# PSUM bank assignment and its waits in the routed mixture-of-experts item loop (gate/up products and turned hidden blocks)

A Trainium2 kernel in raw Bass, reviewed for correctness before it was run.

## The reference

~~~python
import math
import jax, jax.numpy as jnp
from jax import lax
import numpy as np
D_MODEL = 1024
BATCH = 1
SEQ = 128
DEPTH = 2
DEC_BATCH = 1
DEC_SEQ = 512
PAST_LEN = 128
GRID_W = 64
HEAD_DIM = 64
H_NA = 6
H_DN = 4
H_DF = 6
W_NA = H_NA * HEAD_DIM
W_DN = H_DN * HEAD_DIM
W_DF = H_DF * HEAD_DIM
DF_QK = HEAD_DIM // 2
WIN_R = 8
WIN_C = 16
QCB = 16
KCB = 32
CONV_K = 5
CHUNK = 64
Q_BLOCK = 128
D_FF = 2816
N_EXPERTS = 8
TOP_K = 2
MOE_FF = 1408
N_DENSE = (DEPTH + 1) // 2
N_MOE = DEPTH // 2
ALPHA = (2 * DEPTH) ** 0.25
BETA_INIT = (8 * DEPTH) ** -0.25
LN_EPS = 1e-5
RMS_EPS = 1e-6
ROPE_BASE = 10000.0
NEG_INF = -1e30
PROJ_SIZES = (W_NA, W_NA, W_NA, 3 * W_DN, W_DN, 2 * H_DN, 2 * H_DN, W_DF, W_DF, W_DF)
P_IN = 3 * W_NA + 4 * W_DN + 4 * H_DN + 3 * W_DF
kernel_name = 'hybrid_natten_deltanet_diffattn_step'
def layer_norm(x, g, b):
    xf = x.astype(jnp.float32)
    mu = jnp.mean(xf, axis=-1, keepdims=True)
    var = jnp.mean(jnp.square(xf - mu), axis=-1, keepdims=True)
    return ((xf - mu) * lax.rsqrt(var + LN_EPS) * g + b).astype(x.dtype)
def rms_norm(x, g):
    xf = x.astype(jnp.float32)
    return (xf * lax.rsqrt(jnp.mean(xf * xf, axis=-1, keepdims=True) + RMS_EPS) * g).astype(x.dtype)
def l2norm(x):
    return x * lax.rsqrt(jnp.sum(x * x, axis=-1, keepdims=True) + RMS_EPS)
def adaln(cond, w, b):
    m = jax.nn.silu(cond) @ w + b
    return [t[:, None, :] for t in jnp.split(m, 6, axis=-1)]
def modulate(x, shift, scale):
    return x * (1.0 + scale) + shift
def split_proj(p):
    B, L, _ = p.shape
    offs, acc = [], 0
    for s in PROJ_SIZES[:-1]:
        acc += s
        offs.append(acc)
    qa, ka, va, qkv_b, gate_b, a_b, b_b, qc, kc, vc = jnp.split(p, offs, axis=-1)
    na = lambda t: t.reshape(B, L, H_NA, HEAD_DIM)
    df = lambda t: t.reshape(B, L, H_DF, 2, DF_QK)
    return (na(qa), na(ka), na(va), qkv_b, gate_b,
            a_b.reshape(B, L, 2, H_DN), b_b.reshape(B, L, 2, H_DN),
            df(qc), df(kc), vc.reshape(B, L, H_DF, HEAD_DIM))
def map_query_blocks(fn, q):
    B, L = q.shape[:2]
    qb = jnp.moveaxis(q.reshape(B, L // Q_BLOCK, Q_BLOCK, *q.shape[2:]), 1, 0)
    out = lax.map(fn, qb)
    return jnp.moveaxis(out, 0, 1).reshape(B, L, *out.shape[3:])
def softmax_attend(qi, k, v):
    s = jnp.einsum('bqhd,bkhd->bhqk', qi, k, preferred_element_type=jnp.float32) * HEAD_DIM ** -0.5
    p = jax.nn.softmax(s, axis=-1).astype(v.dtype)
    return jnp.einsum('bhqk,bkhd->bqhd', p, v)
def diff_lambda(lam_p, layer):
    lam_init = 0.8 - 0.6 * math.exp(-0.3 * layer)
    lp = lam_p.astype(jnp.float32)
    lam = jnp.exp(jnp.sum(lp[0] * lp[1])) - jnp.exp(jnp.sum(lp[2] * lp[3])) + lam_init
    return lam, lam_init
def diff_attend(qi, k, v, lam):
    s = jnp.einsum('bqhid,bkhid->bhiqk', qi, k, preferred_element_type=jnp.float32) * DF_QK ** -0.5
    p = jax.nn.softmax(s, axis=-1)
    a = (p[:, :, 0] - lam * p[:, :, 1]).astype(v.dtype)
    return jnp.einsum('bhqk,bkhd->bqhd', a, v)
def axial_rope(x):
    N, R = x.shape[1], x.shape[-1]
    nf = R // 4
    inv = ROPE_BASE ** (-jnp.arange(nf, dtype=jnp.float32) / nf)
    t = jnp.arange(N)
    pos = jnp.stack([t // GRID_W, t % GRID_W], axis=-1).astype(jnp.float32)
    ang = pos[:, :, None] * inv
    cos, sin = jnp.cos(ang)[:, None], jnp.sin(ang)[:, None]
    xr = x.astype(jnp.float32).reshape(*x.shape[:-1], 2, 2, nf)
    x1, x2 = xr[..., 0, :], xr[..., 1, :]
    out = jnp.stack([x1 * cos - x2 * sin, x1 * sin + x2 * cos], axis=-2)
    return out.reshape(x.shape).astype(x.dtype)
def neighbourhood_attend(q, k, v, kc, vc, rpb):
    B, N, H, Dh = q.shape
    rows = N // GRID_W
    wr = min(WIN_R, rows)
    ncb = GRID_W // QCB
    r = jnp.arange(rows)
    row_idx = jnp.clip(r - wr // 2, 0, rows - wr)[:, None] + jnp.arange(wr)
    ks = jnp.clip(jnp.arange(ncb) * QCB - WIN_C // 2, 0, GRID_W - KCB)
    col_idx = ks[:, None] + jnp.arange(KCB)
    qcol = (jnp.arange(ncb) * QCB)[:, None] + jnp.arange(QCB)
    cs = jnp.clip(qcol - WIN_C // 2, 0, GRID_W - WIN_C)
    kcol = col_idx[:, None, :]
    valid = (kcol >= cs[..., None]) & (kcol < cs[..., None] + WIN_C)
    dr = row_idx - r[:, None] + (WIN_R - 1)
    dc = jnp.clip(kcol - qcol[..., None] + (WIN_C - 1), 0, 2 * WIN_C - 2)
    bias = rpb[:, dr[:, None, None, :, None], dc[None, :, :, None, :]].astype(jnp.float32)
    ri, ci = row_idx[:, :, None, None], col_idx[None, None]
    kb = k.reshape(B, rows, GRID_W, H, Dh)[:, ri, ci]
    vb = v.reshape(B, rows, GRID_W, H, Dh)[:, ri, ci]
    qb = q.reshape(B, rows, ncb, QCB, H, Dh)
    scale = Dh ** -0.5
    s_loc = jnp.einsum('brjqhd,brwjkhd->bhrjqwk', qb, kb, preferred_element_type=jnp.float32) * scale + bias
    s_loc = jnp.where(valid[:, :, None, :], s_loc, NEG_INF)
    s_ctx = jnp.einsum('brjqhd,bmhd->bhrjqm', qb, kc, preferred_element_type=jnp.float32) * scale
    nl = wr * KCB
    s = jnp.concatenate([s_loc.reshape(*s_loc.shape[:5], nl), s_ctx], axis=-1)
    p = jax.nn.softmax(s, axis=-1).astype(v.dtype)
    p_loc = p[..., :nl].reshape(s_loc.shape)
    o = (jnp.einsum('bhrjqwk,brwjkhd->brjqhd', p_loc, vb)
         + jnp.einsum('bhrjqm,bmhd->brjqhd', p[..., nl:], vc))
    return o.reshape(B, N, H * Dh)
def short_conv(x, w):
    return lax.conv_general_dilated(x, w[:, None, :], window_strides=(1,),
                                    padding=[(CONV_K // 2, CONV_K // 2)],
                                    dimension_numbers=('NWC', 'WIO', 'NWC'),
                                    feature_group_count=x.shape[-1])
def gated_delta_chunked(q, k, v, g, beta, s0):
    B, L, H, Dk = q.shape
    Dv = v.shape[-1]
    n = L // CHUNK
    def chunks(t):
        t = t.reshape(B, n, CHUNK, H, *t.shape[3:])
        return jnp.moveaxis(jnp.moveaxis(t, 1, 0), 3, 2)
    q, k, v, g, beta = (chunks(t) for t in (q, k, v, g, beta))
    gc = jnp.cumsum(g, axis=-1)
    idx = jnp.arange(CHUNK)
    incl = idx[:, None] >= idx[None, :]
    strict = idx[:, None] > idx[None, :]
    decay = jnp.exp(jnp.where(incl, gc[..., :, None] - gc[..., None, :], -jnp.inf))
    kb = k * beta[..., None]
    a_mat = jnp.where(strict, jnp.einsum('nbhck,nbhsk->nbhcs', kb, k) * decay, 0.0)
    rhs = jnp.concatenate([v * beta[..., None], kb * jnp.exp(gc)[..., None]], axis=-1)
    sol = lax.linalg.triangular_solve(a_mat, rhs, left_side=True, lower=True, unit_diagonal=True)
    value, k_cum = sol[..., :Dv], sol[..., Dv:]
    attn_q = jnp.einsum('nbhck,nbhsk->nbhcs', q, k) * decay
    q_dec = q * jnp.exp(gc)[..., None]
    k_tail = k * jnp.exp(gc[..., -1:] - gc)[..., None]
    c_dec = jnp.exp(gc[..., -1])
    def step(S, xs):
        qd, kcd, val, aq, kt, cd = xs
        v_new = val - jnp.einsum('bhck,bhkv->bhcv', kcd, S)
        o = jnp.einsum('bhck,bhkv->bhcv', qd, S) + jnp.einsum('bhcs,bhsv->bhcv', aq, v_new)
        S = S * cd[..., None, None] + jnp.einsum('bhck,bhcv->bhkv', kt, v_new)
        return S, o
    S, o = lax.scan(step, s0, (q_dec, k_cum, value, attn_q, k_tail, c_dec))
    o = jnp.moveaxis(jnp.moveaxis(o, 2, 3), 0, 1).reshape(B, L, H, Dv)
    return o, S
def delta_mixer(qkv, gate, a, b, conv_w, a_log, dt_bias, onorm, s0):
    B, L, _ = qkv.shape
    u = jax.nn.silu(short_conv(qkv, conv_w)).astype(jnp.float32)
    q, k, v = jnp.split(u, 3, axis=-1)
    q = l2norm(q.reshape(B, L, H_DN, HEAD_DIM)) * HEAD_DIM ** -0.5
    k = l2norm(k.reshape(B, L, H_DN, HEAD_DIM))
    v = v.reshape(B, L, H_DN, HEAD_DIM)
    g = -jnp.exp(a_log.astype(jnp.float32)) * jax.nn.softplus(a.astype(jnp.float32) + dt_bias.astype(jnp.float32))
    beta = jax.nn.sigmoid(b.astype(jnp.float32))
    s0 = s0.astype(jnp.float32)
    o_f, s_f = gated_delta_chunked(q, k, v, g[:, :, 0], beta[:, :, 0], s0[:, 0])
    rev = lambda t: jnp.flip(t, axis=1)
    o_b, s_b = gated_delta_chunked(rev(q), rev(k), rev(v), rev(g[:, :, 1]), rev(beta[:, :, 1]), s0[:, 1])
    o = o_f + rev(o_b)
    o = rms_norm(o, onorm) * jax.nn.silu(gate.reshape(B, L, H_DN, HEAD_DIM).astype(jnp.float32))
    return o.reshape(B, L, W_DN).astype(qkv.dtype), jnp.stack([s_f, s_b], axis=1)
def context_mixer(h, w_in_l, conv_l, alog_l, dtb_l, onorm_l, lam_l, subln_l, w_out_l, layer):
    B, L, _ = h.shape
    qa, ka, va, qkv_b, gate_b, a_b, b_b, qc, kc, vc = split_proj(h @ w_in_l)
    oa = map_query_blocks(lambda qi: softmax_attend(qi, ka, va), qa)
    s0 = jnp.zeros((B, 2, H_DN, HEAD_DIM, HEAD_DIM), jnp.float32)
    ob, s_dn = delta_mixer(qkv_b, gate_b, a_b, b_b, conv_l, alog_l, dtb_l, onorm_l, s0)
    lam, lam_init = diff_lambda(lam_l, layer)
    oc = map_query_blocks(lambda qi: diff_attend(qi, kc, vc, lam), qc)
    oc = rms_norm(oc, subln_l) * (1.0 - lam_init)
    o = jnp.concatenate([oa.reshape(B, L, W_NA), ob, oc.reshape(B, L, W_DF)], axis=-1) @ w_out_l
    return o, (ka, va, kc.reshape(B, L, H_DF, HEAD_DIM), vc, s_dn.astype(h.dtype))
def latent_mixer(h, ck_na, cv_na, ck_df, cv_df, s_dn, w_in_l, rpb_l, conv_l, alog_l, dtb_l, onorm_l,
                 lam_l, subln_l, w_out_l, layer):
    B, N, _ = h.shape
    Lc = ck_df.shape[1]
    qa, ka, va, qkv_b, gate_b, a_b, b_b, qc, kc, vc = split_proj(h @ w_in_l)
    oa = neighbourhood_attend(qa, ka, va, ck_na, cv_na, rpb_l)
    ob, _ = delta_mixer(qkv_b, gate_b, a_b, b_b, conv_l, alog_l, dtb_l, onorm_l, s_dn)
    qc = axial_rope(qc.reshape(B, N, 2 * H_DF, DF_QK)).reshape(B, N, H_DF, 2, DF_QK)
    kc = axial_rope(kc.reshape(B, N, 2 * H_DF, DF_QK)).reshape(B, N, H_DF, 2, DF_QK)
    k_all = jnp.concatenate([kc, ck_df.reshape(B, Lc, H_DF, 2, DF_QK)], axis=1)
    v_all = jnp.concatenate([vc, cv_df], axis=1)
    lam, lam_init = diff_lambda(lam_l, layer)
    oc = map_query_blocks(lambda qi: diff_attend(qi, k_all, v_all, lam), qc)
    oc = rms_norm(oc, subln_l) * (1.0 - lam_init)
    return jnp.concatenate([oa, ob, oc.reshape(B, N, W_DF)], axis=-1) @ w_out_l
def swiglu(h, wg, wu, wd):
    return (jax.nn.silu(h @ wg) * (h @ wu)) @ wd
def moe_swiglu(h, router_w, router_b, wg, wu, wd):
    B, L, D = h.shape
    t = h.reshape(B * L, D)
    logits = (t @ router_w + router_b).astype(jnp.float32)
    top_v, top_i = lax.top_k(logits, TOP_K)
    w = jax.nn.softmax(top_v, axis=-1)
    gates = jnp.sum(jax.nn.one_hot(top_i, N_EXPERTS, dtype=jnp.float32) * w[..., None], axis=1).astype(t.dtype)
    y = jnp.zeros_like(t)
    for e in range(N_EXPERTS):
        y = y + gates[:, e:e + 1] * swiglu(t, wg[e], wu[e], wd[e])
    return y.reshape(B, L, D)
def setup_inputs(seed: int = 0) -> dict:
    ks = jax.random.split(jax.random.key(seed), 32)
    def nrm(i, shape, scale):
        return jax.random.normal(ks[i], shape, jnp.float32) * scale
    def gain(i, shape):
        return 1.0 + nrm(i, shape, 0.02)
    D = D_MODEL
    s_in = D ** -0.5
    dt = jnp.exp(jax.random.uniform(ks[14], (DEPTH, 2, H_DN), jnp.float32, math.log(1e-3), math.log(1e-1)))
    return {
        'x_prompt': nrm(0, (BATCH, SEQ, D), 1.0),
        'x_sample': nrm(1, (DEC_BATCH, DEC_SEQ, D), 1.0),
        'cache_na_k': nrm(2, (DEC_BATCH, DEPTH, PAST_LEN, H_NA, HEAD_DIM), 1.0),
        'cache_na_v': nrm(3, (DEC_BATCH, DEPTH, PAST_LEN, H_NA, HEAD_DIM), 1.0),
        'cache_df_k': nrm(4, (DEC_BATCH, DEPTH, PAST_LEN, H_DF, HEAD_DIM), 1.0),
        'cache_df_v': nrm(5, (DEC_BATCH, DEPTH, PAST_LEN, H_DF, HEAD_DIM), 1.0),
        'state_dn': nrm(6, (DEC_BATCH, DEPTH, 2, H_DN, HEAD_DIM, HEAD_DIM), 0.2),
        'c': nrm(7, (DEC_BATCH, D), 1.0),
        'c_ctx': nrm(8, (D,), 1.0),
        'ada_w': nrm(9, (DEPTH, D, 6 * D), 0.5 * s_in),
        'ada_b': nrm(10, (DEPTH, 6 * D), 0.02),
        'w_in': nrm(11, (DEPTH, D, P_IN), s_in),
        'conv_dn': nrm(12, (DEPTH, CONV_K, 3 * W_DN), CONV_K ** -0.5),
        'a_log_dn': jnp.log(jax.random.uniform(ks[13], (DEPTH, 2, H_DN), jnp.float32, 1.0, 16.0)),
        'dt_bias_dn': dt + jnp.log(-jnp.expm1(-dt)),
        'onorm_dn': gain(15, (DEPTH, HEAD_DIM)),
        'rpb_na': nrm(16, (DEPTH, H_NA, 2 * WIN_R - 1, 2 * WIN_C - 1), 0.05),
        'lambda_df': nrm(17, (DEPTH, 4, DF_QK), 0.1),
        'subln_df': gain(18, (DEPTH, HEAD_DIM)),
        'w_out': nrm(19, (DEPTH, D, D), s_in * BETA_INIT),
        'ln1_g': gain(20, (DEPTH, D)),
        'ln1_b': nrm(21, (DEPTH, D), 0.02),
        'ln2_g': gain(22, (DEPTH, D)),
        'ln2_b': nrm(23, (DEPTH, D), 0.02),
        'ffn_w_gate': nrm(24, (N_DENSE, D, D_FF), s_in),
        'ffn_w_up': nrm(25, (N_DENSE, D, D_FF), s_in),
        'ffn_w_down': nrm(26, (N_DENSE, D_FF, D), D_FF ** -0.5 * BETA_INIT),
        'router_w': nrm(27, (N_MOE, D, N_EXPERTS), s_in),
        'router_b': nrm(28, (N_MOE, N_EXPERTS), 0.01),
        'moe_w_gate': nrm(29, (N_MOE, N_EXPERTS, D, MOE_FF), s_in),
        'moe_w_up': nrm(30, (N_MOE, N_EXPERTS, D, MOE_FF), s_in),
        'moe_w_down': nrm(31, (N_MOE, N_EXPERTS, MOE_FF, D), MOE_FF ** -0.5 * BETA_INIT),
    }
def reference(x_prompt, x_sample, cache_na_k, cache_na_v, cache_df_k, cache_df_v, state_dn, c,
              c_ctx, ada_w, ada_b, w_in, conv_dn, a_log_dn, dt_bias_dn, onorm_dn, rpb_na, lambda_df,
              subln_df, w_out, ln1_g, ln1_b, ln2_g, ln2_b, ffn_w_gate, ffn_w_up, ffn_w_down,
              router_w, router_b, moe_w_gate, moe_w_up, moe_w_down):
    def channel_mixer(h, layer):
        i = layer // 2
        if layer % 2 == 0:
            return swiglu(h, ffn_w_gate[i], ffn_w_up[i], ffn_w_down[i])
        return moe_swiglu(h, router_w[i], router_b[i], moe_w_gate[i], moe_w_up[i], moe_w_down[i])
    y_prompt = x_prompt
    ctx_tensors = []
    for l in range(DEPTH):
        sh1, sc1, g1, sh2, sc2, g2 = adaln(c_ctx[None, :], ada_w[l], ada_b[l])
        o, tensors = context_mixer(modulate(y_prompt, sh1, sc1), w_in[l], conv_dn[l], a_log_dn[l],
                                   dt_bias_dn[l], onorm_dn[l], lambda_df[l], subln_df[l], w_out[l], l)
        y_prompt = layer_norm(ALPHA * y_prompt + g1 * o, ln1_g[l], ln1_b[l])
        y_prompt = layer_norm(ALPHA * y_prompt + g2 * channel_mixer(modulate(y_prompt, sh2, sc2), l),
                              ln2_g[l], ln2_b[l])
        ctx_tensors.append(tensors)
    new_na_k = jnp.stack([t[0] for t in ctx_tensors], axis=1)
    new_na_v = jnp.stack([t[1] for t in ctx_tensors], axis=1)
    new_df_k = jnp.stack([t[2] for t in ctx_tensors], axis=1)
    new_df_v = jnp.stack([t[3] for t in ctx_tensors], axis=1)
    new_dn_state = jnp.stack([t[4] for t in ctx_tensors], axis=1)
    y_sample = x_sample
    for l in range(DEPTH):
        sh1, sc1, g1, sh2, sc2, g2 = adaln(c, ada_w[l], ada_b[l])
        o = latent_mixer(modulate(y_sample, sh1, sc1), cache_na_k[:, l], cache_na_v[:, l],
                         cache_df_k[:, l], cache_df_v[:, l], state_dn[:, l], w_in[l], rpb_na[l],
                         conv_dn[l], a_log_dn[l], dt_bias_dn[l], onorm_dn[l], lambda_df[l], subln_df[l],
                         w_out[l], l)
        y_sample = layer_norm(ALPHA * y_sample + g1 * o, ln1_g[l], ln1_b[l])
        y_sample = layer_norm(ALPHA * y_sample + g2 * channel_mixer(modulate(y_sample, sh2, sc2), l),
                              ln2_g[l], ln2_b[l])
    return (y_prompt, y_sample, new_na_k, new_na_v, new_df_k, new_df_v, new_dn_state)
_drawn_inputs = setup_inputs
def setup_inputs(seed=0):
    import zlib
    import numpy as np
    out = dict(_drawn_inputs(seed))
    spreads = {}
    factors = {'cache_na_k': 8.0,
     'cache_na_v': 7.747,
     'cache_df_k': 5.517,
     'cache_df_v': 5.072,
     'state_dn': 8.0,
     'onorm_dn': 55.389,
     'rpb_na': 200.0,
     'lambda_df': 22.411,
     'subln_df': 40.39,
     'router_b': 60.593}
    for name, (base, spread) in spreads.items():
        noise = np.random.default_rng([zlib.crc32(name.encode()), seed]).standard_normal(out[name].shape)
        drawn = base * np.exp(spread * noise) if base else spread * noise
        out[name] = __import__('jax').numpy.asarray(drawn.astype(out[name].dtype))
    for name, factor in factors.items():
        out[name] = (out[name] * factor).astype(out[name].dtype)
    return out
~~~

## The kernel before

This version failed with a data race:

~~~text
PsumBankConflict: PSUM bank conflict (core 0): PE WRITE(psum) and the earlier Activation READ(psum) both use PSUM bank 3, partitions 0-31, and nothing orders them: the earlier instruction is Activation instruction #955 and engine PE is only synchronized with Activation instructions through #954. Two engines may not access one 2048-byte PSUM bank within the same 32-partition quadrant at the same time, reads included and whether or not their bytes overlap (here partitions 0-127 on Activation and 0-127 on PE): the bank is one single-ported RAM per partition and the hardware does not arbitrate. On trn2 the NEFF runs to completion and NRT reports TRAINIUM_NC_ERROR_TYPE_PSUM_COLLISION (NRT_EXEC_COMPLETED_WITH_ERR, code 1004), a colliding read can return corrupted data and a colliding Activation or DVE write is mostly dropped; measured for every pairing of a PE write, an Activation read or write and a DVE read or write in one block, clean across quadrants and across banks. Order the two with a semaphore wait, or put them on different banks. (neuron-cc's scheduler fences such pairs, in a pass concourse does not run; Tile serializes the accesses to each PSUM bank.)
Prior Instruction I-24058 : ACT TensorCopy wait:S[moe_hidden_turned]>=1 out=[dt.float32r@stage_rounded_set+16384:[[28420, 128], [1, 128]]] in=[dt.float32@psum_set+1536:[[4096, 128], [1, 128]]]  update:S[act_moe_hidden_high]++1
[cut]
~~~

Parts that the change does not touch are left out, as marked.

~~~python
import math
from contextlib import ExitStack
import numpy as np
import concourse.bass as bass
from concourse import mybir
ALU = mybir.AluOpType
ACT = mybir.ActivationFunctionType
F32 = mybir.dt.float32
U32 = mybir.dt.uint32
F32R = mybir.dt.float32r
AX = mybir.AxisListType
P = 128
D = 1024
KD = D // P
TILES = 5
TOK = TILES * P
HALF = TOK // 2
DEPTH = 2
HD = 64
H_NA, H_DN, H_DF = 6, 4, 6
W_NA, W_DN, W_DF = H_NA * HD, H_DN * HD, H_DF * HD
DFQ = HD // 2
GRID_W, ROWS = 64, 8
WIN_R, WIN_C = 8, 16
CONV_K = 5
UNIT_FF = 1408
UF = UNIT_FF // P
DENSE_UNITS, EXPERTS = 2, 8
TOP_K = 2
ITEMS = (TOP_K * TOK - EXPERTS) // P + EXPERTS
MORE_ITEMS = ITEMS - EXPERTS
GU_LOADS = UF
DN_LOADS = (UF + 1) // 2
ITEM_LOADS = GU_LOADS + DN_LOADS
M_SLOTS, M_HI = 6, 4
M_AHEAD = M_HI - 1
POOL_LOW = (2, 5, 8, 11, 14)
ALPHA = (2 * DEPTH) ** 0.25
LN_EPS, RMS_EPS = 1e-5, 1e-6
NEG = -1e30
BANK = 512
KEPT = 11460
ADA_LOADS = 6 * D // P // 2
ADA_FIRST = ADA_LOADS // 3
ADA_EARLY = 8
FEAT_TILES = 18
FEAT_LOADS = FEAT_TILES // 2
TOKM_LOADS = 4
OUT_LOADS = 4
FIRST_FEAT = ADA_FIRST
FIRST_TOKM = FIRST_FEAT + FEAT_LOADS
SECOND_ADA = FIRST_TOKM + TOKM_LOADS
FIRST_OUT = SECOND_ADA + ADA_LOADS - ADA_FIRST
LOADS = FIRST_OUT + OUT_LOADS
RING = 4
RING_W = 2 * KD * P
FIXED_IN_SLOT = [sum((i + 3) % RING == s for i in range(LOADS)) for s in range(RING)]
DOWN_BLOCKS = [(g, f) for g in range(2) for f in range(UF)]
DOWN_LOADS = (3, 3, 3, 2, 4, 3, 2, 2)
HALF_LOADS = len(DOWN_LOADS) // 2
UNIT_LOADS = UF + len(DOWN_LOADS)
UNIT_IN_SLOT = [len(range(s, UNIT_LOADS, RING)) for s in range(RING)]
ADDS = 2 * 5
C_ID, C_UP, C_LO, C_ONE, C_BLK = (P * i for i in range(5))
C_KEEP = 5 * P
C_LEV = C_KEEP
NLEV = 7
C_ROPE = C_LEV + 2 * NLEV * P
C_BIAS = C_ROPE + P + 2 * 512
SHIFT_W = 63 + P
C_IOTA = C_BIAS + SHIFT_W + GRID_W
C_MOE = C_IOTA + EXPERTS
C_ALL = C_MOE + 128
PR_SUB, PR_ON = 0, HD
PR_ALOG, PR_DTB = 2 * HD, 2 * HD + 8
PR_LAM = PR_DTB + 8
PR_RB = PR_LAM + 4 * DFQ
PR_CONV = PR_RB + EXPERTS
PR_SC = PR_CONV + 6 * CONV_K
PR_RW = PR_SC + 4
PR_WAB = PR_RW + KD * EXPERTS
PR_ALL = PR_WAB + KD * 16
VT_W = 1040
NA_J = 14
HALF_R2 = 27216
UNITS_DN = 5
JOBS = TILES * (H_NA + H_DF)
SLOTS = 6
# ... lines 89 to 137 left out
def build(nc, x_in, cond_in, ada_bias_in, const_in, par_in, ln_in, ada_in, feat_in, tokm_in, out_in,
          unit_in, down_in, moe_gu_in, moe_down_in, zero_in, ctx_na_k, ctx_na_v, ctx_df_k, ctx_df_v, state_in, rpb_in,
          y_prompt, y_sample, new_na_k, new_na_v, new_df_k, new_df_v, new_state):
    with ExitStack() as ctx:
        arena = ctx.enter_context(nc.sbuf_tensor("arena", [P, KEPT], F32))
        twins = {}
        def twin(name, n):
            with nc.sbuf_tensor(name, [P, n], F32) as plain:
                pass
            twins[name] = ctx.enter_context(nc.sbuf_tensor(name + "_rounded", [P, n], F32R))
            return plain[:, :]
        psum = ctx.enter_context(nc.psum_tensor("psum", [P, 8 * BANK], F32))
# ... lines 150 to 169 left out
        X = take(TILES * D)
# ... lines 171 to 179 left out
        RL = take(4 * D)
        ring = twin("ring", RING * RING_W)
        slot = [ring[:, s * RING_W:(s + 1) * RING_W] for s in range(RING)]
        HTO = twin("input", KD * TOK)
        HT = HTO.rearrange("p (k t) -> p k t", k=KD)
        O = HTO.rearrange("p (t d) -> p t d", t=TILES)
        R12 = twin("stage", FEAT_TILES * TOK + TILES * VT_W + 11700)
        R1 = R12[:, 0:FEAT_TILES * TOK + TILES * VT_W]
        FT = R1[:, 0:FEAT_TILES * TOK].rearrange("p (i t) -> p i t", i=FEAT_TILES)
        VT = R1[:, FEAT_TILES * TOK:].rearrange("p (t d) -> p t d", t=TILES)
        OT = R1[:, 0:KD * TOK].rearrange("p (k t) -> p k t", k=KD)
        OT_HI = R1[:, KD * TOK:2 * KD * TOK].rearrange("p (k t) -> p k t", k=KD)
        R2 = R12[:, FEAT_TILES * TOK + TILES * VT_W:]
        hid_hi, hid_lo, hi_r, acc_r, hth_r = parts(R12, UF * TOK, UF * TOK, 2 * RING_W, TILES * D, KD * TOK)
        HID_HI, HID_LO = (r.rearrange("p (f t) -> p f t", f=UF) for r in (hid_hi, hid_lo))
        ACC = acc_r.rearrange("p (t d) -> p t d", t=TILES)
        HT_HI = hth_r.rearrange("p (k t) -> p k t", k=KD)
# ... lines 197 to 200 left out
        def words(p):
            return RING_W if p < UF else DOWN_LOADS[p - UF] * BANK
        def high(ap):
            return r32(ap).bitcast(F32)
        def r32(ap):
# ... lines 206 to 210 left out
        A, AQ, E, AS, XX, XT = (b.rearrange("p (d h j) -> p d h j", d=2, h=4) for b in (bA, bAQ, bE, bS, bX, bXT))
        KV = bKV.rearrange("p (t c) -> p t c", t=TILES)
# ... lines 213 to 234 left out
        M_HIGH = [m_hi[:, i * RING_W:(i + 1) * RING_W] for i in range(M_HI)]
        M_SLOT = slot + [m_more[:, i * RING_W:(i + 1) * RING_W] for i in range(M_SLOTS - RING)]
        XT_HI, XT_LO = (m_xt[:, i * D:(i + 1) * D] for i in range(2))
        XS = [m_xs[:, i * D:(i + 1) * D] for i in range(2)]
        GT_HI, GT_LO = (m_hid[:, i * UF * P:(i + 1) * UF * P].rearrange("p (f t) -> p f t", f=UF) for i in range(2))
        OE = [m_out[:, i * D:(i + 1) * D] for i in range(2)]
        HG = [m_hg[:, i * P:(i + 1) * P] for i in range(4)]
        HB = R12[:, (M_HI + M_SLOTS - RING) * RING_W:][:, 0:TILES * D].rearrange("p (t d) -> p t d", t=TILES)
        YS = [R12[:, j * TILES * D:(j + 1) * TILES * D].rearrange("p (t d) -> p t d", t=TILES) for j in range(2)]
# ... lines 244 to 247 left out
        xs_dram = nc.dram_tensor("moe_rows_in", [ITEMS * P, D], F32).ap()
        ys_dram = nc.dram_tensor("moe_rows_out", [ITEMS * P, D], F32).ap()
        def sem(name):
            return ctx.enter_context(nc.semaphore(name))
# ... lines 252 to 398 left out
        ADDED = ADDS // 2
        PROJ = FEAT_LOADS + TOKM_LOADS + 1
        CREDIT = 3
# ... lines 402 to 415 left out
        LOGITS, TURNED, COUNTED = 1, 2, 3
        MOVED, CHOSEN, GAPS, PLACED, NAMED, WEIGHED = 1, 2, 3, 4, 5, 6
# ... lines 418 to 430 left out
        ALL_M = ITEMS * ITEM_LOADS
# ... lines 432 to 448 left out
        N_BIASED, N_FIVE = biased_before[-1], five_before[-1]
        PROMPT_JOBS = H_NA + H_DF
        LAST_PROMPT_NA, LAST_PROMPT_DF = H_NA - 1, PROMPT_JOBS - 1
        SEGMENTS = ((0, PROMPT_JOBS), (PROMPT_JOBS, JOBS))
        DN_PE_N = 2 + 2 * (NLEV - 1) + 3
        DN_V = 4 + 2 * (NLEV - 1) + 3
        DN_A = 1 + (NLEV - 2) + 1
        DN_G = 6 + (NLEV - 1)
# ... lines 457 to 572 left out
        def _(pe):
            pe.wait_ge(s_const, 32)
            pe.wait_ge(s_scond, 1)
            pe.matmul(bank(7, 0, 8), ident, ident[:, 0:8], start=True, stop=True).then_inc(ring_used, CREDIT)
            for l in range(DEPTH):
                def rows_of(i, banks):
# ... lines 579 to 601 left out
                def turn_input(second):
                    for k in range(KD):
# ... lines 604 to 606 left out
                        for t in range(1, TILES):
                            pe.transpose(bank(b, (t - 1) * P, t * P), xt[t][:, k * P:(k + 1) * P], ident)
                        pe.transpose(bank(b + 1, 0, P), xt[0][:, k * P:(k + 1) * P], ident).then_inc(s_tr, 1)
                pe.wait_ge(a_ada, 4 * ADA_LOADS * l + 4 * ADA_FIRST)
                pe.wait_ge(s_x_in, 16 * TILES)
# ... lines 612 to 688 left out
                for n, tiles in enumerate(dn_units):
                    vb, ab, gb = (c * (UNITS_DN * l + n) for c in (DN_V, DN_A, DN_G))
                    for d in range(2):
# ... lines 692 to 704 left out
                        for h in range(4):
                            col = gct[:, gcol[d][t] + h:gcol[d][t] + h + 1]
                            mm = pe.matmul(bank(b + 2, h * P, (h + 1) * P), col.broadcast_to([P, P]), ident,
                                           start=True, stop=True)
                        mm.then_inc(s_dn[d], 1)
# ... lines 710 to 715 left out
                    for d in range(2):
                        pe.wait_ge(g_dn[d], gb + 5)
                        pe.wait_ge(v_dn[d], vb + 3)
                        for h in range(4):
                            mm = pe.matmul(bank(4 * d, h * P, (h + 1) * P), AS[:, d, h, :], ident, start=True, stop=True)
                        mm.then_inc(s_dn[d], 1)
                    for m in range(1, NLEV):
# ... lines 723 to 743 left out
                    S = states[0 if n == 0 else 1]
# ... lines 745 to 748 left out
                    for d in range(2):
                        cols = slice(tiles[d] * P, (tiles[d] + 1) * P)
                        for q in range(2):
                            pe.matmul(bank(4 * d + 3, q * P, (q + 1) * P), FT[:, 8 + q, cols], S[:, d, q, :], start=True, stop=True)
                        for q in range(2):
                            mm = pe.matmul(bank(4 * d + 3, (2 + q) * P, (3 + q) * P), FT[:, 6 + q, cols], S[:, d, q, :],
                                           start=True, stop=True)
                        mm.then_inc(s_dn[d], 1)
# ... lines 757 to 812 left out
                def turn_probs(j):
# ... lines 814 to 818 left out
                    for s in range(1 if t == 0 else TILES):
                        if s == 4:
                            pe.wait_ge(v_o, JOBS * l + j)
                        dst = bank(6, s * P, (s + 1) * P) if s < 4 else bank(7, 0, P)
                        mm = pe.matmul(dst, pr[:, s * P:(s + 1) * P], ident, start=True, stop=True)
                    mm.then_inc(s_pt, 1)
                def mix_values(j):
# ... lines 826 to 847 left out
                for t in range(TILES):
                    pe.wait_ge(v_fin, TILES * l + t + 1)
                    for g in range(2):
# ... lines 851 to 853 left out
                        for j in range(4):
                            k = 4 * g + j
                            mm = pe.transpose(bank(n % 4, j * P, (j + 1) * P), O[:, t, k * P:(k + 1) * P], ident)
                        mm.then_inc(s_ot, 1)
                def gate_rows(second):
                    for c in range(2):
                        for g in range(2):
                            for j in range(4):
                                k = 4 * g + j
                                m = 2 * (KD * (5 if second else 2) + k) + c
                                mm = pe.matmul(bank(4 + 2 * c + g, j * P, (j + 1) * P), mod[:, m:m + 1].broadcast_to([P, P]),
                                               ident, start=True, stop=True)
                            mm.then_inc(s_gb, 1)
                pe.wait_ge(a_ada, 4 * ADA_LOADS * (l + 1))
# ... lines 868 to 890 left out
                for u in range(DENSE_UNITS if l == 0 else 0):
                    U = units_before(l) + u
# ... lines 893 to 915 left out
                    for c, n_blocks in enumerate(DOWN_LOADS):
# ... lines 917 to 921 left out
                        for j in range(n_blocks):
# ... lines 923 to 927 left out
                            for n, t in enumerate((0, 1, 2, 3, 4) if g == 0 else (4, 0, 1, 2, 3)):
# ... lines 929 to 932 left out
                                b = t if t < 4 else (4, 7)[g]
                                cols = slice(t * P, (t + 1) * P)
                                for m, (x, w) in enumerate(((HID_HI, hi), (HID_HI, lo), (HID_LO, hi))):
                                    mm = pe.matmul(bank(b), r32(x[:, f, cols]), w[:, j, :],
                                                   start=(f == 0 and m == 0), stop=(f == UF - 1 and m == 2))
                                    if j == 0 and n == 0 and m == 0:
                                        mm.then_inc(ring_used, 1)
                                if f == UF - 1:
                                    mm.then_inc(s_down, 1)
                pe.matmul(bank(6, 0, 8), ident, ident[:, 0:8], start=True, stop=True).then_inc(ring_used, 1)
            for k in range(KD):
                for g in range(2):
# ... lines 945 to 947 left out
            def turn_back(n):
# ... lines 949 to 951 left out
                for j in range(4):
                    mm = pe.transpose(bank(4 + n % 4, j * P, (j + 1) * P), HT[:, 4 * g + j, t * P:(t + 1) * P], ident)
                mm.then_inc(s_hb, 1)
            for n in range(4):
                turn_back(n)
            pe.wait_ge(v_route, MOVED)
            for t in range(TILES):
                mm = pe.transpose(bank(2, t * EXPERTS, (t + 1) * EXPERTS), lgT[:, t * P:(t + 1) * P], ident[0:EXPERTS, 0:EXPERTS])
            mm.then_inc(s_route, 1)
            for n in range(4, 2 * TILES):
                turn_back(n)
            pe.wait_ge(v_route, CHOSEN)
            c3 = m_both.rearrange("p (t e) -> p t e", t=TILES)
            pe.matmul(bank(3, 0, TILES * EXPERTS), upper, m_both, start=True, stop=False)
            for t in range(TILES - 1):
                n = TILES - 1 - t
                pe.matmul(bank(3, (t + 1) * EXPERTS, TILES * EXPERTS), ones,
                          c3[:, t:t + 1, :].broadcast_to([P, n, EXPERTS]), start=False, stop=(t == TILES - 2))
            pe.matmul(bank(2, 64, 64 + TILES * EXPERTS), ones, m_both, start=True, stop=True).then_inc(s_route, 1)
            def turn_rows(i):
                pe.wait_ge(s_mx[i % 2], 16 * (i // 2 + 1))
                if i:
                    pe.wait_ge(v_mxl, i)
                for k in range(KD):
                    mm = pe.transpose(bank(6 + k // 4, (k % 4) * P, (k % 4 + 1) * P), XS[i % 2][:, k * P:(k + 1) * P], ident)
                mm.then_inc(s_mxt, 1)
            def turn_hidden(i, f):
                h = UF * i + f
                pe.wait_ge(v_mh, h + 1)
                if h >= 4:
                    pe.wait_ge(v_mhl, h - 3)
                pe.transpose(bank(3, (h % 4) * P, (h % 4 + 1) * P), HG[h % 4], ident).then_inc(s_mtr, 1)
            pe.wait_ge(a_hb, 2 * TILES)
            turn_rows(0)
            for i in range(ITEMS):
                for f in range(UF):
                    h, q = UF * i + f, m_load(i, f)
                    pe.wait_ge(*m_low_done(i, f))
                    if f == 0:
                        pe.wait_ge(v_mxl, i + 1)
                    if h >= 3:
                        pe.wait_ge(v_mh, h - 2)
                    hi, lo = (r32(w).rearrange("p (k c) -> p k c", k=KD) for w in (M_HIGH[q % M_HI], M_SLOT[q % M_SLOTS]))
                    for k in range(KD):
                        cols = slice(k * P, (k + 1) * P)
                        for m, (x, w) in enumerate(((XT_HI, hi), (XT_HI, lo), (XT_LO, hi))):
                            mm = pe.matmul(bank(h % 3, 0, 2 * P), r32(x[:, cols]), w[:, k, :],
                                           start=(k == 0 and m == 0), stop=(k == KD - 1 and m == 2))
                            if q and k == 0 and m == 0:
                                mm.then_inc(m_used, 1)
                    mm.then_inc(s_mgu, 1)
                    if f:
                        turn_hidden(i, f - 1)
                for c in range(DN_LOADS):
                    p = GU_LOADS + c
                    q = m_load(i, p)
                    pe.wait_ge(*m_low_done(i, p))
                    if c == 0 and i:
                        pe.wait_ge(a_mo, 2 * i)
                    hi, lo = (r32(w) for w in (M_HIGH[q % M_HI], M_SLOT[q % M_SLOTS]))
                    for j in range(m_words(p) // D):
                        f = 2 * c + j
                        pe.wait_ge(v_mhl, UF * i + f + 1)
                        for g in range(2):
                            at = slice(j * D + g * BANK, j * D + (g + 1) * BANK)
                            for m, (x, w) in enumerate(((GT_HI, hi), (GT_HI, lo), (GT_LO, hi))):
                                mm = pe.matmul(bank(4 + g), r32(x[:, f, :]), w[:, at],
                                               start=(f == 0 and m == 0), stop=(f == UF - 1 and m == 2))
# ... lines 1020 to 1028 left out
        def _(act):
            act.wait_ge(s_cond, 32)
            act.activation(scond, cond, ACT.Silu).then_inc(s_scond, 1)
            link = Links(act, a_link)
            for l in range(DEPTH):
# ... lines 1034 to 1042 left out
                def condition(i):
                    row, at = row_first if i < ADA_FIRST else row_second, (i % 2) * 256
                    act.wait_ge(s_ada, 2 * ADA_LOADS * l + s_ada_rows(i))
                    act.copy(row[:, at:at + 256], bank(place_of(i), 0, 256)[0:2]).then_inc(a_ada, 2)
                def condition_end(i):
                    act.wait_ge(s_ada, 2 * ADA_LOADS * l + s_ada_columns(i))
# ... lines 1049 to 1057 left out
                def input_high(k, second):
                    if k % 2 == 0:
                        act.wait_ge(v_ht, 16 * l + 8 * second + k + 2)
                    else:
                        act.wait_ge(a_ht, 16 * l + 8 * second + k + 1)
                    act.copy(r32(HT_HI[:, k, :]), HT[:, k, :]).then_inc(a_hth, 1)
                def projection_high(n):
                    act.wait_ge(*fixed_landed(l, FIRST_FEAT + n))
                    act.wait_ge(ring_used, place(l, FIRST_FEAT + n) - 1 + CREDIT)
                    act.copy(r32(proj_hi[n % 2]), slot[fixed_slot(FIRST_FEAT + n)]).then_inc(a_ph, 1)
                act.wait_ge(v_x2, mixed_before(l))
                projection_high(0)
# ... lines 1070 to 1073 left out
                for i in range(1, FEAT_TILES, 2):
                    projection_high(i // 2 + 1)
                    act.wait_ge(s_feat, 18 * l + i + 1)
                    b = 2 * (i % 4)
                    act.copy(FT[:, i, :].rearrange("p (g t) -> p g t", g=2),
                             psum[:, b * BANK:(b + 2) * BANK].rearrange("p (g t) -> p g t", g=2)[:, :, 0:HALF]).then_inc(a_feat, 1)
                for n in range(1, 25, 2):
# ... lines 1081 to 1083 left out
                    if n == 17:
                        act.wait_ge(s_par, 16 * (l + 1))
                        act.copy(r32(ab_hi), par[:, PR_WAB:PR_WAB + KD * 16]).then_inc(a_ph, 1)
                    act.wait_ge(s_tokm, 25 * l + n + 1)
                    w = 256 if c < 4 else 16
                    act.copy(VT[:, t, c * 256:c * 256 + w], bank([0, 1, 2, 3, 6, 7][n % 6], 0, w)).then_inc(a_tokm, 1)
                act.wait_ge(s_kt, 2 * l + 1)
                act.wait_ge(v_x2, mixed_before(l))
                act.copy(kout[:, 0:512], bank(6)).then_inc(a_kout, 1)
                for i in range(6):
                    condition(ADA_FIRST + i)
                    condition_end(ADA_FIRST + i)
                    act.wait_ge(v_conv, 6 * l + i + 1)
                    act.activation(FT[:, 6 + i, :], conv_y[:, (i % 2) * TOK:(i % 2 + 1) * TOK], ACT.Silu).then_inc(a_silu, 1)
                for i in range(6, ADA_EARLY):
                    condition(ADA_FIRST + i)
                    condition_end(ADA_FIRST + i)
                act.wait_ge(v_tokm, 13 * l + 13)
                act.wait_ge(a_tokm, 12 * l + 12)
                act.activation(VT[:, :, 768:1024], VT[:, :, 768:1024], ACT.Silu).then_inc(a_gsil, 1)
                for j in range(4):
                    if j:
# ... lines 1106 to 1115 left out
                for t in range(TILES):
                    act.wait_ge(s_kvt, 5 * l + t + 1)
                    act.copy(KV[:, t, :], bank(t)).then_inc(a_kv, 1)
                ab = VT[:, :, 1024:1040]
                act.wait_ge(v_z, l + 1)
# ... lines 1121 to 1129 left out
                for n in range(UNITS_DN):
# ... lines 1131 to 1141 left out
                    for m in range(1, NLEV - 1):
                        for d in range(2):
                            act.wait_ge(s_dn[d], pb + 2 + 2 * m)
                            act.copy(XX[:, d], bank(4 * d + 1).rearrange("p (h j) -> p h j", h=4)).then_inc(a_dn[d], 1)
                    for d in range(2):
                        act.wait_ge(s_dn[d], pb + DN_PE_N - 1)
                        act.copy(VN[:, d], bank(4 * d, 0, 256)).then_inc(a_dn[d], 1)
                act.wait_ge(v_lam, l + 1)
                act.activation(lamw, lamw, ACT.Exp).then_inc(a_lam, 1)
# ... lines 1151 to 1169 left out
                def move_probs(j):
                    w = P if jobs[j][0] == 0 else 4 * P
                    act.wait_ge(s_pt, JOBS * l + j + 1)
                    if j >= 2:
                        act.wait_ge(s_pv, JOBS * l + j - 1)
                    act.copy(probT[j % 2][:, 0:w], bank(6, 0, w)).then_inc(a_pt, 1)
                for lo, hi in SEGMENTS:
                    exps(lo)
# ... lines 1178 to 1182 left out
                def out_high(c):
                    act.wait_ge(*fixed_landed(l, FIRST_OUT + c))
                    act.wait_ge(ring_used, place(l, FIRST_OUT + c) - 1 + CREDIT)
                    act.copy(r32(proj_hi[c % 2]), slot[fixed_slot(FIRST_OUT + c)]).then_inc(a_oh, 1)
                act.wait_ge(s_pv, JOBS * (l + 1))
                out_high(0)
# ... lines 1189 to 1191 left out
                for n in range(10):
                    t, g = n // 2, n % 2
                    act.wait_ge(s_ot, 10 * l + n + 1)
                    act.copy(r32(OT_HI[:, 4 * g:4 * g + 4, t * P:(t + 1) * P]), bank(n % 4).rearrange("p (k j) -> p k j", k=4)).then_inc(a_ot, 1)
                def move_gate_rows(second):
                    for c in range(2):
                        for g in range(2):
                            act.wait_ge(s_gb, 8 * l + 4 * second + 2 * c + g + 1)
                            act.copy(g_row[c][:, g * BANK:(g + 1) * BANK], bank(4 + 2 * c + g)).then_inc(a_gb, 1)
                for d in range(2):
                    act.wait_ge(v_st[d], UNITS_DN * (l + 1))
# ... lines 1203 to 1217 left out
                for u in range(DENSE_UNITS if l == 0 else 0):
                    U = units_before(l) + u
                    def weights_high(p):
                        act.wait_ge(*unit_landed(l, u, p))
                        act.wait_ge(ring_used, unit_place(l, u, p) - 1 + CREDIT)
                        act.copy(r32(hi_at(p, words(p))), slot[p % RING][:, 0:words(p)]).then_inc(a_hi, 1)
                    def hidden_high(f):
                        act.wait_ge(v_hid, hidden(U, f + 1))
                        act.copy(r32(HID_HI[:, f, :]), HID_LO[:, f, :]).then_inc(a_hh, 1)
                    weights_high(0)
                    for f in range(UF):
# ... lines 1229 to 1231 left out
                        act.activation(HID_LO[:, f, :].rearrange("p (g t) -> p g t", g=2),
                                       psum[:, b * BANK:(b + 2) * BANK].rearrange("p (g t) -> p g t", g=2)[:, :, 0:HALF],
                                       ACT.Silu).then_inc(a_sg, 1)
                        if f:
                            hidden_high(f - 1)
                    hidden_high(UF - 1)
                    for p in range(UF + 1, UNIT_LOADS):
                        weights_high(p)
                if l == 0:
                    deviations(2)
            def moe_high(q):
                i, p = m_item(q)
                act.wait_ge(*m_landed(q))
                if q >= M_HI:
                    act.wait_ge(m_used, q - M_HI + 1)
                n = m_words(p)
                act.copy(r32(M_HIGH[q % M_HI][:, 0:n]), M_SLOT[q % M_SLOTS][:, 0:n]).then_inc(a_mhi, 1)
            def rows_high(i):
                act.wait_ge(s_mxt, i + 1)
                act.copy(r32(XT_HI), psum[:, 6 * BANK:8 * BANK]).then_inc(a_mxh, 1)
            def hidden_turned_high(h):
                act.wait_ge(s_mtr, h + 1)
                act.copy(r32(GT_HI[:, h % UF, :]), bank(3, (h % 4) * P, (h % 4 + 1) * P)).then_inc(a_mhh, 1)
            def move_out(i):
                if i >= 2:
                    act.wait_ge(s_mst, 16 * (i - 1))
                for g in range(2):
                    act.wait_ge(s_mdn, 2 * i + g + 1)
                    act.copy(OE[i % 2][:, g * BANK:(g + 1) * BANK], bank(4 + g)).then_inc(a_mo, 1)
            for q in range(M_AHEAD):
                moe_high(q)
            for n in range(2 * TILES):
                act.wait_ge(s_hb, n + 1)
                act.copy(HB[:, n // 2, (n % 2) * BANK:(n % 2 + 1) * BANK], bank(4 + n % 4)).then_inc(a_hb, 1)
            act.wait_ge(v_route, GAPS)
            act.activation(wts[:, 0:5], wts[:, 0:5], ACT.Exp).then_inc(a_rt, 1)
            rows_high(0)
            for i in range(ITEMS):
                for p in range(ITEM_LOADS):
                    q = m_load(i, p)
                    if q + M_AHEAD < ALL_M:
                        moe_high(q + M_AHEAD)
                    if p == 0 and i:
                        move_out(i - 1)
                    if p < UF:
                        h = UF * i + p
                        act.wait_ge(s_mgu, h + 1)
                        if h >= 4:
                            act.wait_ge(s_mtr, h - 3)
                        act.activation(HG[h % 4], bank(h % 3, 0, P), ACT.Silu).then_inc(a_msg, 1)
                    if 1 <= p <= UF:
                        hidden_turned_high(UF * i + p - 1)
                    if p == UF + 1 and i + 1 < ITEMS:
                        rows_high(i + 1)
            move_out(ITEMS - 1)
            for t in range(TILES):
                act.wait_ge(s_gt[t], 32)
                act.wait_ge(v_route, WEIGHED)
                act.activation(YS[0][:, t, :], YS[0][:, t, :], ACT.Identity, scale=wts[:, 5 + t:6 + t]).then_inc(a_y, 1)
            act.wait_ge(v_var, 3 * DEPTH)
            link(act.activation(rstd, mv.rearrange("p (t c) -> p t c", t=TILES)[:, :, 1], ACT.Ln, bias=LN_EPS))
            act.activation(rstd, rstd, ACT.Exp, scale=-0.5).then_inc(a_rstd, 1)
        @block.vector
        def _(v):
            for i, (s, n) in enumerate(((v_x2, 1), (v_acc, ADDED), (v_hid, 1)), 1):
                v.memset(unused[:, i:i + 1], 0.0).then_inc(s, n)
            def biases(l, n):
                v.tensor_copy(ada_bias, ada_bias_all[:, n]).then_inc(v_ab, 1)
                v.wait_ge(v_ab, 2 * l + 1)
                b3 = ada_bias.rearrange("p (s c f) -> p s c f", s=2, c=3)[:, :, 1, :]
                v.tensor_scalar(b3, b3, 1.0, None, ALU.add).then_inc(v_ab, 1)
            def moe_low(q):
# ... lines 1304 to 1306 left out
                w = M_SLOT[q % M_SLOTS][:, 0:n]
                v.tensor_tensor(r32(w), w, high(M_HIGH[q % M_HI][:, 0:n]), ALU.subtract).then_inc(v_mlo, 1)
            def route():
                thr, nums, first, tri = (m_const[:, a:b] for a, b in ((0, 4), (4, 13), (16, 24), (24, 88)))
# ... lines 1311 to 1354 left out
                link(v.tensor_tensor(m_cum, m_off, m_more_n, ALU.add))
                cmp = m_cmp.rearrange("p (i e) -> p i e", e=EXPERTS)
                link(v.tensor_tensor(cmp, nums.unsqueeze(2).broadcast_to([P, MORE_ITEMS, EXPERTS]),
                                     m_cum.unsqueeze(1).broadcast_to([P, MORE_ITEMS, EXPERTS]), ALU.is_ge))
                link(v.tensor_reduce(m_ex[:, 0:MORE_ITEMS], cmp, AX.X, ALU.add))
                v.tensor_scalar(m_exu[:, 0:MORE_ITEMS].bitcast(U32), m_ex[:, 0:MORE_ITEMS], float(EXPERTS - 1), None, ALU.min).then_inc(v_route, 1)
                v.wait_ge(a_rt, 1)
                link(v.tensor_scalar(wts[:, 5:10], wts[:, 0:5], 1.0, None, ALU.add))
                link(v.reciprocal(wts[:, 5:10], wts[:, 5:10]))
                v.tensor_tensor(wts[:, 10:15], wts[:, 0:5], wts[:, 5:10], ALU.mult).then_inc(v_route, 1)
            def moe_items():
                def rows_low(i):
                    v.wait_ge(a_mxh, i + 1)
                    v.tensor_tensor(r32(XT_LO), psum[:, 6 * BANK:8 * BANK], high(XT_HI), ALU.subtract).then_inc(v_mxl, 1)
                rows_low(0)
                for i in range(ITEMS):
                    for p in range(ITEM_LOADS):
                        q = m_load(i, p)
                        if p < UF:
                            h = UF * i + p
                            v.wait_ge(a_msg, h + 1)
                            v.tensor_tensor(HG[h % 4], HG[h % 4], bank(h % 3, P, 2 * P), ALU.mult).then_inc(v_mh, 1)
                        if 1 <= p <= UF:
                            h = UF * i + p - 1
                            v.wait_ge(a_mhh, h + 1)
                            v.tensor_tensor(r32(GT_LO[:, h % UF, :]), bank(3, (h % 4) * P, (h % 4 + 1) * P), high(GT_HI[:, h % UF, :]),
                                            ALU.subtract).then_inc(v_mhl, 1)
                        if p == UF + 1 and i + 1 < ITEMS:
                            rows_low(i + 1)
                        n = q + 2
                        if n < ALL_M and n % ITEM_LOADS not in POOL_LOW:
                            moe_low(n)
            v.wait_ge(s_cond, 32)
            biases(0, slice(0, 6 * KD))
            link = Links(v, v_link)
            for l in range(DEPTH):
                v.wait_ge(s_par, 16 * (l + 1))
                v.wait_ge(a_ada, 4 * ADA_LOADS * l + 4 * ADA_FIRST)
                def move_input(second, ks):
                    for k in ks:
                        v.wait_ge(s_tr, 16 * l + 8 * second + k + 1)
                        at = 2 * (3 * KD * second + k)
                        for c, (lo, hi, src) in enumerate(((0, P, bank(2 * (k % 4) + 1, 0, P)), (P, TOK, bank(2 * (k % 4))))):
                            v.tensor_scalar(HT[:, k, lo:hi], src, mod[:, at + 2 * KD + c:at + 2 * KD + c + 1],
                                            mod[:, at + c:at + c + 1], ALU.mult, ALU.add).then_inc(v_ht, 1)
                def input_low(k, second):
                    v.wait_ge(a_hth, 16 * l + 8 * second + k + 1)
                    v.tensor_tensor(r32(HT[:, k, :]), HT[:, k, :], high(HT_HI[:, k, :]), ALU.subtract).then_inc(v_htl, 1)
                def projection_low(n):
                    v.wait_ge(a_ph, PROJ * l + n + 1)
                    w = slot[fixed_slot(FIRST_FEAT + n)]
                    v.tensor_tensor(r32(w), w, high(proj_hi[n % 2]), ALU.subtract).then_inc(v_pl, 1)
                for k in range(0, KD, 2):
                    move_input(0, (k,))
# ... lines 1409 to 1421 left out
                for n in range(0, 25, 2):
# ... lines 1423 to 1425 left out
                    if n == 18:
                        v.wait_ge(a_ph, PROJ * (l + 1))
                        v.tensor_tensor(r32(ab_lo), par[:, PR_WAB:PR_WAB + KD * 16], high(ab_hi), ALU.subtract).then_inc(v_pl, 1)
                    v.wait_ge(s_tokm, 25 * l + n + 1)
                    w = 256 if c < 4 else 16
# ... lines 1431 to 1486 left out
                v.wait_ge(v_beta, 2 * (l + 1))
                id4 = ident.unsqueeze(1).broadcast_to([P, 4, P])
                for n, tiles in enumerate(dn_units):
                    pb, ab_, gb, vb = (c * (UNITS_DN * l + n) for c in (DN_PE_N, DN_A, DN_G, DN_V))
# ... lines 1491 to 1513 left out
                    S = states[0 if n == 0 else 1]
# ... lines 1515 to 1706 left out
                for u in range(DENSE_UNITS if l == 0 else 0):
                    U = units_before(l) + u
                    def weights_low(p):
                        v.wait_ge(a_hi, UNIT_LOADS * U + p + 1)
                        w = slot[p % RING][:, 0:words(p)]
                        v.tensor_tensor(r32(w), w, high(hi_at(p, words(p))), ALU.subtract).then_inc(v_lo, 1)
                    def hidden_low(f):
                        v.wait_ge(a_hh, UF * U + f + 1)
                        h = HID_LO[:, f, :]
                        v.tensor_tensor(r32(h), h, high(HID_HI[:, f, :]), ALU.subtract).then_inc(v_hl, 1)
                    def add(g):
                        for n, t in enumerate((0, 1, 2, 3, 4) if g == 0 else (4, 0, 1, 2, 3)):
# ... lines 1719 to 1760 left out
        def _(pool):
            link = Links(pool, g_link)
            def moe_pool():
# ... lines 1764 to 1771 left out
                for i in range(ITEMS):
                    for p in POOL_LOW:
# ... lines 1774 to 1776 left out
                        w = M_SLOT[q % M_SLOTS][:, 0:n]
                        pool.tensor_tensor(r32(w), w, high(M_HIGH[q % M_HI][:, 0:n]), ALU.subtract).then_inc(g_mlo, 1)
                pool.wait_ge(s_mst, 16 * ITEMS)
                for t in range(TILES):
# ... lines 1781 to 1789 left out
            for l in range(DEPTH):
# ... lines 1791 to 1837 left out
                for c in range(OUT_LOADS):
                    pool.wait_ge(a_oh, OUT_LOADS * l + c + 1)
                    w = slot[fixed_slot(FIRST_OUT + c)]
                    pool.tensor_tensor(r32(w), w, high(proj_hi[c % 2]), ALU.subtract).then_inc(g_ol, 1)
                if l == 1:
                    moe_pool()
# ... lines 1844 to 1848 left out
                for u in range(DENSE_UNITS):
                    U = units_before(l) + u
                    pool.wait_ge(a_hi, UNIT_LOADS * U + 1)
                    pool.tensor_tensor(r32(slot[0]), slot[0], high(hi_at(0, RING_W)), ALU.subtract).then_inc(g_lo, 1)
                pool.wait_ge(a_gb, 8 * (l + 1))
                for n, t in enumerate((4, 0, 1, 2, 3)):
                    pool.wait_ge(v_acc, added(DENSE_UNITS) - 4 + n)
                    pool.tensor_tensor(ACC[:, t, :], ACC[:, t, :], g_row[0 if t == 0 else 1], ALU.mult).then_inc(g_xg, 1)
_PROGRAM_INPUTS = ["x", "cond", "ada_bias", "const", "par", "ln", "ada", "feat", "tokm", "out", "unit", "down", "moe_gu", "moe_down", "zero", "ctx_na_k", "ctx_na_v",
                   "ctx_df_k", "ctx_df_v", "state", "rpb"]
_OUTS = [("y_prompt", (P, D)), ("y_sample", (4 * P, D)), ("new_na_k", (DEPTH, P, W_NA)), ("new_na_v", (DEPTH, P, W_NA)),
         ("new_df_k", (DEPTH, P, W_DF)), ("new_df_v", (DEPTH, P, W_DF)), ("new_dn_state", (DEPTH, 2, H_DN, HD, HD))]
def lay_out(x_prompt, x_sample, cache_na_k, cache_na_v, cache_df_k, cache_df_v, state_dn, c, c_ctx, ada_w, ada_b, w_in,
            conv_dn, a_log_dn, dt_bias_dn, onorm_dn, rpb_na, lambda_df, subln_df, w_out, ln1_g, ln1_b, ln2_g, ln2_b,
            ffn_w_gate, ffn_w_up, ffn_w_down, router_w, router_b, moe_w_gate, moe_w_up, moe_w_down):
    L = DEPTH
# ... lines 1865 to 1920 left out
def kernel(**inputs):
# ... lines 1922 to 1925 left out
    args = [nc.dram_tensor(f"in_{n}", arrays[n].shape, F32, kind="ExternalInput").ap() for n in _PROGRAM_INPUTS]
    args += [nc.dram_tensor(f"out_{n}", shape, F32, kind="ExternalOutput").ap() for n, shape in _OUTS]
# ... lines 1928 to 1934 left out
~~~

## The change

The change removes a PSUM bank conflict in the expert loop, where four turned hidden blocks shared bank 3 while PE, ACT and DVE worked on different blocks. The gate/up products now alternate between banks 0 and 1. The turned hidden blocks alternate between banks 2 and 3, one block to a bank. The PE waits are tightened to a depth of two, so that a bank is written again only after ACT and DVE have finished with its earlier block.

~~~diff
--- before.py
+++ after.py
@@ -977,26 +977,26 @@
                 mm.then_inc(s_mxt, 1)
             def turn_hidden(i, f):
                 h = UF * i + f
                 pe.wait_ge(v_mh, h + 1)
-                if h >= 4:
-                    pe.wait_ge(v_mhl, h - 3)
-                pe.transpose(bank(3, (h % 4) * P, (h % 4 + 1) * P), HG[h % 4], ident).then_inc(s_mtr, 1)
+                if h >= 2:
+                    pe.wait_ge(v_mhl, h - 1)
+                pe.transpose(bank(2 + h % 2, 0, P), HG[h % 4], ident).then_inc(s_mtr, 1)
             pe.wait_ge(a_hb, 2 * TILES)
             turn_rows(0)
             for i in range(ITEMS):
                 for f in range(UF):
                     h, q = UF * i + f, m_load(i, f)
                     pe.wait_ge(*m_low_done(i, f))
                     if f == 0:
                         pe.wait_ge(v_mxl, i + 1)
-                    if h >= 3:
-                        pe.wait_ge(v_mh, h - 2)
+                    if h >= 2:
+                        pe.wait_ge(v_mh, h - 1)
                     hi, lo = (r32(w).rearrange("p (k c) -> p k c", k=KD) for w in (M_HIGH[q % M_HI], M_SLOT[q % M_SLOTS]))
                     for k in range(KD):
                         cols = slice(k * P, (k + 1) * P)
                         for m, (x, w) in enumerate(((XT_HI, hi), (XT_HI, lo), (XT_LO, hi))):
-                            mm = pe.matmul(bank(h % 3, 0, 2 * P), r32(x[:, cols]), w[:, k, :],
+                            mm = pe.matmul(bank(h % 2, 0, 2 * P), r32(x[:, cols]), w[:, k, :],
                                            start=(k == 0 and m == 0), stop=(k == KD - 1 and m == 2))
                             if q and k == 0 and m == 0:
                                 mm.then_inc(m_used, 1)
                     mm.then_inc(s_mgu, 1)
@@ -1250,9 +1250,9 @@
                 act.wait_ge(s_mxt, i + 1)
                 act.copy(r32(XT_HI), psum[:, 6 * BANK:8 * BANK]).then_inc(a_mxh, 1)
             def hidden_turned_high(h):
                 act.wait_ge(s_mtr, h + 1)
-                act.copy(r32(GT_HI[:, h % UF, :]), bank(3, (h % 4) * P, (h % 4 + 1) * P)).then_inc(a_mhh, 1)
+                act.copy(r32(GT_HI[:, h % UF, :]), bank(2 + h % 2, 0, P)).then_inc(a_mhh, 1)
             def move_out(i):
                 if i >= 2:
                     act.wait_ge(s_mst, 16 * (i - 1))
                 for g in range(2):
@@ -1277,9 +1277,9 @@
                         h = UF * i + p
                         act.wait_ge(s_mgu, h + 1)
                         if h >= 4:
                             act.wait_ge(s_mtr, h - 3)
-                        act.activation(HG[h % 4], bank(h % 3, 0, P), ACT.Silu).then_inc(a_msg, 1)
+                        act.activation(HG[h % 4], bank(h % 2, 0, P), ACT.Silu).then_inc(a_msg, 1)
                     if 1 <= p <= UF:
                         hidden_turned_high(UF * i + p - 1)
                     if p == UF + 1 and i + 1 < ITEMS:
                         rows_high(i + 1)
@@ -1372,13 +1372,13 @@
                         q = m_load(i, p)
                         if p < UF:
                             h = UF * i + p
                             v.wait_ge(a_msg, h + 1)
-                            v.tensor_tensor(HG[h % 4], HG[h % 4], bank(h % 3, P, 2 * P), ALU.mult).then_inc(v_mh, 1)
+                            v.tensor_tensor(HG[h % 4], HG[h % 4], bank(h % 2, P, 2 * P), ALU.mult).then_inc(v_mh, 1)
                         if 1 <= p <= UF:
                             h = UF * i + p - 1
                             v.wait_ge(a_mhh, h + 1)
-                            v.tensor_tensor(r32(GT_LO[:, h % UF, :]), bank(3, (h % 4) * P, (h % 4 + 1) * P), high(GT_HI[:, h % UF, :]),
+                            v.tensor_tensor(r32(GT_LO[:, h % UF, :]), bank(2 + h % 2, 0, P), high(GT_HI[:, h % UF, :]),
                                             ALU.subtract).then_inc(v_mhl, 1)
                         if p == UF + 1 and i + 1 < ITEMS:
                             rows_low(i + 1)
                         n = q + 2
~~~

## The check

The check is the build for the chip, then a run in the instruction-level simulator with its race detector on. The run must end, and the outputs must be finite and agree with the reference within bounds. The ways it can end:

A. it passes
B. a data race: two accesses to the same memory (SBUF, PSUM or DRAM) that nothing orders, a PSUM bank conflict among them
C. a semaphore race: a wait that different increments can meet, or an increment or clear that is not ordered with a wait and can change what the wait sees
D. deadlock or hang: instructions wait on each other for ever, whether the build finds the cycle, the simulator stops, or the run times out
E. NaN or inf turns up in an output or on the way
F. wrong values: finite, but they differ from the reference by more than the check allows
G. a read of memory that was never written or still holds another tile's data, or an access out of bounds
H. the build refuses the kernel: no space, an operand or instruction that the hardware rules do not allow, or a check of the builder such as low-precision accumulation
I. the chip stops the program with an error

## The review, before the run

The rule that applies is in the Trainium skill's PSUM page: two engines may not touch one bank within the same quadrant at once, reads included. Every access here covers partitions 0-127, so ordering must hold for whole banks.

**Banks 2 and 3 (turned hidden).** PE writes them in `pe.transpose(bank(2 + h % 2, 0, P), ...)`. ACT reads them in `hidden_turned_high` after `s_mtr >= h + 1`. DVE reads them after `a_mhh >= h + 1`.
- The next PE write to the same bank is block h+2, which waits for `v_mhl >= h + 1`. That is DVE's subtraction of block h, which itself waited for ACT's copy of block h.
- Both readers are therefore ordered before the write. The old report, "synchronized ... through #954", fits ordering carried through DVE: `v_mh >= 2` covers Silu(1) but not the copy after it. The new wait covers that copy.
- The parity runs on h, not f, so it keeps alternating from h = 11i+10 to 11i+11.

**Banks 0 and 1 (gate/up).** PE writes block h after `v_mh >= h - 1`, which means DVE's product of block h-2 is done. That product waited for `a_msg >= h - 1`, so the Silu read is covered too. ACT's read of columns 0-127 and DVE's read of columns 128-255 are ordered by `v.wait_ge(a_msg, h + 1)`.

**First uses.** Bank 2 is now first written by `turn_hidden(0, 0)`, where gate/up block 2 used to be first.
- Routing left DVE reads on banks 2 and 3.
- `turn_hidden(0, 0)` waits for `v_mh >= 1`. Gate/up block 0 already waited for `v_mxl >= 1`, and DVE produces both after routing.
- Banks 0 and 1 at h = 0 and 1 keep the ordering they had before.

**Accumulation bits.** A transpose no longer shares a bank with another live block. The 24-matmul gate/up group has its bank to itself until it is read, so no `start` can clear an open group.

**Deadlock.** Neither tightened wait adds a real dependency.
- `turn_hidden(h)` already needs `v_mh >= h + 1`, and DVE issues the subtraction of block h-2 before the product of block h.
- Gate/up block h needs `v_mh >= h - 1`, which an earlier `turn_hidden(h - 2)` has already waited for.
- The weight pipeline closes too: low parts for load q are made at DVE step q-2 (or on Pool), and high parts at ACT step q-3.

**Other buffers.**
- `HG[h % 4]` is rewritten only after `s_mtr >= h - 3`, that is, after transpose h-4.
- `M_HIGH` has four slots. `moe_high(q + 3)` waits for `m_used >= q`, so load q-1 has been consumed.
- `GT_HI` and `GT_LO` are rewritten in item i+1 only after PE has passed item i's down products.
- Banks 4 and 5 are held by `a_mo >= 2 * i`.
- Banks 6 and 7 are held by `v_mxl >= i`.
- `XT_HI` and `XT_LO` are held by `s_mxt`, which PE raises after the gate/up products of the item before.

**Operands and numerics.** The DVE operations have one PSUM input each. Shapes stay [128,128] and [128,256], output dtypes do not change, and every old `h % 3` and bank 3 use shown in the item loop has moved. The arithmetic is unchanged.

**Least trusted place.** The earlier run stopped near h = 0 or 1 of 187 blocks, so most of the item loop and the tail have not yet been exercised.
- `act.wait_ge(s_mst, 16 * (i - 1))` uses one semaphore for stores out of two `OE` buffers. At i = 2 the wait is for 16. If stores 0 and 1 can both be in flight, increments from both can add up to it. The Trainium skill's DMA page warns of exactly this.
- It is safe if the issuing queue waits for one store before the next, but those lines are not shown. The code uses a semaphore per parity for `s_mx` and one per tile for `s_gt`, which suggests the hazard was known.
- The dynamic expert loads from item 8 on and the final gathers are also first-time paths.

Chances: A 0.60, B 0.10, C 0.08, D 0.06, E 0.02, F 0.08, G 0.03, H 0.02, I 0.01.

Forecast: A

## The result

The version passed the check. It also gave the right result on a Trainium2 chip.

## Why

**The earlier failure, counted.** The prior instruction in the report waits on `moe_hidden_turned` at 1 and reads PSUM from element 1536, which is bank 3, column 0. It is therefore ACT's copy of turned block 0. In ACT's code order at p = 1, `Silu` of block 1 comes just before that copy, which matches "through #954". The PE write that follows is the transpose of block 1 into columns 128-255 of the same bank. Its `pe.wait_ge(v_mh, h + 1)` waits for DVE's product 1, and through it for `Silu` 1, but not for the copy. Different columns are no defence, because the reported rule works by bank and quadrant.

**Turned blocks now.** `bank(2 + h % 2, 0, P)` puts neighbouring blocks in different banks, so transpose 1 (bank 3) cannot meet copy 0 (bank 2). Transpose h+2 returns to the bank of block h after `pe.wait_ge(v_mhl, h - 1)`, which for that block means `v_mhl >= h + 1`. DVE's subtraction of block h is then done. That subtraction waited for `a_mhh >= h + 1`, so ACT's copy of block h is done too.

The split also closes other pairs that the first report did not reach. Under the old layout, ACT's copy of block 1 and DVE's subtraction of block 0 both read bank 3. Transpose 1 did not wait for that subtraction, so its write to bank 3 could meet it as well. Now block 1 is in bank 3 and block 0 in bank 2.

**Gate/up products.** `bank(h % 2, 0, 2 * P)` gives up bank 2 to the turned blocks. Block h waits for `v_mh >= h - 1`, which is DVE's product of block h-2. That product waited for `Silu` of h-2, so both readers are ordered before the write. ACT's `Silu` and DVE's product of one block are ordered by `v.wait_ge(a_msg, h + 1)`.

**A slip that would break it (not run).** Suppose the turned blocks had moved to banks 2 and 3 while the products kept `h % 3` and their old wait. Product block 2 would go to bank 2 straight after transpose 0 wrote there. On `v_mh` PE would have waited for no more than 1, and no printed wait would order it after ACT's copy of block 0. A reader left on `h % 3` would instead take another block's bank, at block 2 for instance.

**Item borders.** Parity follows h and there are 11 blocks per item, so the alternation carries across items. From the second item on, PE has passed the previous item's down loop before an item's first products. There, `pe.wait_ge(v_mhl, UF * i + f + 1)` covers every block up to f = 10.

**No cycle.** In DVE's code order the subtraction of block h-2 stands before the product of block h, and transpose h needs that product anyway. The PE instructions that the new waits depend on come earlier in PE's own order.

**What the evidence does not settle.** Banks and waits changed together. Given DVE's code order, the old `v_mhl` distance might have been enough with the new banks; that was not run. The end of routing, which reads banks 2 and 3, and the store waits behind `s_mst` rest partly on lines left out. The pass shows that they held, not by which line.

## On a chip

A simulator pass leaves open whether the chip's real timing and arithmetic agree with the model; this version also gave the right result on a Trainium2 chip. That one right result is not by itself proof of ordering. The Trainium skill's PSUM page says a collision depends on accesses overlapping in time, so the case for the ordering rests on the waits in the code and on the race detector.

## The review in hindsight

The forecast was right. The deciding step was the bank-by-bank count: "The next PE write to the same bank is block h+2, which waits for `v_mhl >= h + 1`", together with tracing the old report to `Silu(1)` and the copy after it.

It did not say that the old layout held other unordered pairs, such as ACT's copy of block 1 against DVE's subtraction of block 0. Checking that the new split also closes that pair would have made the case stronger.

One step was looser than it needed to be. "which an earlier `turn_hidden(h - 2)` has already waited for" is not visible for the second block of an item, because the transpose of the previous item's last block is not in the printed loop. The printed down-loop wait on `v_mhl` closes the point.

The `s_mst` doubt was fairly marked as resting on lines not shown. It did not come true in the run.

## What to carry to other kernels

When several engines work on neighbouring blocks at once, count PSUM buffers in banks, not in column ranges: four column slots in one bank, on the same partitions, are a single buffer for ordering. After a move, follow every writer and reader of each old and new bank. Check that the next write to a bank waits for the last reader of its previous block, and that this reader itself waited for the others. When one rotation takes over a bank, shrink the rotation that owned it and its wait distance in the same change.
